# A change to a kernel

A Trainium2 kernel in Tile. Each change is traced through the code before it is run; then its result is given, and at the end why.

## The inputs

From the reference program:

~~~python
D_MODEL = 1024
BATCH = 1
SEQ = 2048
DEPTH = 1
CHUNK = 64
GROUP_W = 512
N_GROUPS = 3
D_MIX = N_GROUPS * GROUP_W
H_A = 4
DH_A = GROUP_W // H_A
CONV_K = 4
POOL_WINDOWS = (2, 4, 8, 16)
N_POOL = len(POOL_WINDOWS)
DC_B = GROUP_W // N_POOL
H_C = 4
DH_C = GROUP_W // H_C
N_MEM = 256
EPS = 1e-6
_SIZES = (2 * GROUP_W, GROUP_W, GROUP_W, GROUP_W, 2 * H_A, GROUP_W, GROUP_W, GROUP_W, GROUP_W)
N_IN = sum(_SIZES)
_OFFS = tuple(int(v) for v in np.cumsum(_SIZES)[:-1])
kernel_name = "hybrid_mlstm_pool_memattn_block"
_drawn_inputs = setup_inputs
def setup_inputs(seed: int = 0) -> dict:
    key = jax.random.key(seed)
    ks = jax.random.split(key, 16)
    nrm = jax.random.normal
    f32 = jnp.float32
    x = nrm(ks[0], (BATCH, SEQ, D_MODEL), f32)
    mem = nrm(ks[1], (BATCH, N_MEM, D_MODEL), f32)
    norm_g = 1.0 + 0.1 * nrm(ks[2], (DEPTH, D_MODEL), f32)
    w_in = nrm(ks[3], (DEPTH, D_MODEL, N_IN), f32) * D_MODEL ** -0.5
    b_i = 0.1 * nrm(ks[4], (DEPTH, H_A), f32)
    b_f = jnp.linspace(3.0, 6.0, H_A, dtype=f32)[None, :] + 0.1 * nrm(ks[5], (DEPTH, H_A), f32)
    b_gates = jnp.concatenate([b_i, b_f], axis=-1)
    conv_w = nrm(ks[6], (DEPTH, CONV_K, 2 * GROUP_W), f32) * CONV_K ** -0.5
    conv_b = 0.02 * nrm(ks[7], (DEPTH, 2 * GROUP_W), f32)
    mlstm_norm_g = 1.0 + 0.1 * nrm(ks[8], (DEPTH, GROUP_W), f32)
    pool_w = nrm(ks[9], (DEPTH, N_POOL, DC_B, DC_B), f32) * DC_B ** -0.5
    pool_scale = 1.0 + 0.1 * nrm(ks[10], (DEPTH, GROUP_W), f32)
    mem_norm_g = 1.0 + 0.1 * nrm(ks[11], (DEPTH, D_MODEL), f32)
    w_mem_kv = nrm(ks[12], (DEPTH, D_MODEL, 2 * GROUP_W), f32) * D_MODEL ** -0.5
    w_out = nrm(ks[13], (DEPTH, D_MIX, D_MODEL), f32) * D_MIX ** -0.5
    final_norm_g = 1.0 + 0.1 * nrm(ks[14], (D_MODEL,), f32)
    return {"x": x, "mem": mem, "norm_g": norm_g, "w_in": w_in, "b_gates": b_gates,
            "conv_w": conv_w, "conv_b": conv_b, "mlstm_norm_g": mlstm_norm_g,
            "pool_w": pool_w, "pool_scale": pool_scale, "mem_norm_g": mem_norm_g,
            "w_mem_kv": w_mem_kv, "w_out": w_out, "final_norm_g": final_norm_g}
def setup_inputs(seed=0):
    import zlib
    import numpy as np
    out = dict(_drawn_inputs(seed))
    spreads = {}
    factors = {'conv_b': 24.902, 'mem_norm_g': 8.0, 'mlstm_norm_g': 4.166, 'pool_scale': 4.37}
    for name, (base, spread) in spreads.items():
        noise = np.random.default_rng([zlib.crc32(name.encode()), seed]).standard_normal(out[name].shape)
        drawn = base * np.exp(spread * noise) if base else spread * noise
        out[name] = __import__('jax').numpy.asarray(drawn.astype(out[name].dtype))
    for name, factor in factors.items():
        out[name] = (out[name] * factor).astype(out[name].dtype)
    return out
~~~

## The kernel

This version passes the check below. Parts that the changes do not touch are left out, as marked.

~~~python
import math
from contextlib import ExitStack
import numpy as np
import concourse.bacc as bacc
import concourse.bass as bass
import concourse.tile as tile
from concourse import mybir
from concourse.bass_utils import run_bass_kernel_spmd
from concourse.masks import make_identity
F32 = mybir.dt.float32
F32R = mybir.dt.float32r
AF = mybir.ActivationFunctionType
ALU = mybir.AluOpType
AX = mybir.AxisListType
P = 128
SEQ = 2048
D = 1024
KD = D // P
NB = 4
BW = SEQ // NB
NT = SEQ // P
H = 4
GW = 512
NMEM = 256
MT = NMEM // P
KO = 3 * GW // P
WINS = (2, 4, 8, 16)
EPS = 1e-6
TOKW = (256, 256, 256, 256, 256, 264)
BIG = 1e30
SC = 1.0 / math.sqrt(P)
C_NG, C_MG, C_CW, C_CB, C_OG, C_RAT, NCOL = 0, 8, 16, 48, 56, 64, 128
def hybrid_block(tc, xT, xn, memT, wch, wtok, wtokg, wkm, wvm, wo, pw, cols, bg, gf, out):
    nc = tc.nc
    V, A, G, T = nc.vector, nc.scalar, nc.gpsimd, nc.tensor
    dma = nc.sync.dma_start
    NC_ = NT * H
    def r32(t):
        return t.bitcast(F32)
    now = [0]
    due = []
    def later(n, fn):
        due.append((now[0] + n, fn))
    def tick():
        now[0] += 1
        ready = [f for t, f in due if t <= now[0]]
        due[:] = [(t, f) for t, f in due if t > now[0]]
        for f in ready:
            f()
    def flush():
        while due:
            tick()
    def pool(name, bufs=1, side="left"):
        cm = tc.tile_pool(name=name, bufs=bufs, side=side, reuse_waits="tile")
        return cm, cm.__enter__()
    def close(cm):
        cm.__exit__(None, None, None)
    with ExitStack() as outer:
        cp = outer.enter_context(tc.tile_pool(name="cp", bufs=1))
        dp = outer.enter_context(tc.tile_pool(name="dp", bufs=1, space=bass.MemoryType.DRAM))
        ps = outer.enter_context(tc.tile_pool(name="ps", bufs=2, space=bass.MemoryType.PSUM))
# ... lines 62 to 68 stand in the diff
        mask = const([P, P], "mask")
        mhalf = const([P, 4], "mhalf")
        bgb = const([P, 8], "bgb")
        rt = const([P, NT], "rt")
        rm = const([P, MT], "rm")
        gat = const([P, NT, 8], "gat")
        tcols = const([P, 3, NC_], "tcols")
        decay = const([P, NC_], "decay")
        halo = const([P, 8, 4], "halo")
        d_qk = [dp.tile([P, 4, 8, P], F32, name=f"d_qk{b}", tag=f"d_qk{b}") for b in range(NB)]
        d_y = [dp.tile([P, 4, 8, P], F32, name=f"d_y{b}", tag=f"d_y{b}") for b in range(NB)]
# ... lines 80 to 86 stand in the diff
        make_identity(nc, ident)
        G.memset(mask, 0.0)
# ... lines 89 to 116 stand in the diff
            T.matmul(po, al, bh, start=False, stop=last)
        def rsqrt_mean(dst, src, w, n):
            ms = small([P, 16], "ms")
            V.tensor_scalar(ms[:, :w], src, 1.0 / n, EPS, ALU.mult, ALU.add)
            G.tensor_tensor(dst, ms[:, :w], mhalf[:, :w], ALU.pow)
        def sum_rows(acc, w):
            pr = bank([P, 4], "aux")
            for i in range(w):
                T.matmul(pr[:, i:i + 1], acc[:, i * P:(i + 1) * P], ones[:, 0:1], start=True, stop=True)
            return pr
        def diag(src_cols, w):
            dg = misc([P, 4, P], "dg")
            for i in range(w):
                V.tensor_scalar(dg[:, i], ident, src_cols[:, i:i + 1], None, ALU.mult)
            return dg
        def bcast_rows(dst, dg, w):
            pb = bank([P, 4, P], "aux")
            T.matmul(pb[:, :w], ones, dg[:, :w], start=True, stop=True)
            A.activation(dst, pb[:, :w].rearrange("p a b -> p (a b)"), AF.Copy)
        wshape = [P, KD, P]
# ... lines 137 to 143 stand in the diff
                proj_k(pp, W, b, k)
                if k == 3:
                    tick()
# ... lines 147 to 193 stand in the diff
                if k == 2 and prev is not None:
# ... lines 195 to 217 stand in the diff
        vml = kp.tile([P, MT, GW], F32R, name="vml", tag="k3")
        dma(bgb, bg.partition_broadcast(P))
        def tev(name, w=256):
            return misc([P, w], name, tag="tev", bufs=2)
        mh, ml = [], []
        pvm = [bank([P, GW], "pt") for _ in range(MT)]
        def mem_load():
            macc = tev("macc")
            for i in range(4):
                mh.append(misc([P, 2, NMEM], f"mh{i}", F32R))
                ml.append(misc([P, 2, NMEM], f"ml{i}", F32R))
                raw = misc([P, 2, NMEM], "mraw")
                dma(raw, memT[2 * i:2 * i + 2].rearrange("k p m -> p k m"))
                for q in range(2):
                    k = 2 * i + q
                    g = col[:, C_MG + k:C_MG + k + 1]
                    A.activation(mh[i][:, q], raw[:, q], AF.Copy, scale=g)
                    V.scalar_tensor_tensor(ml[i][:, q], raw[:, q], g, r32(mh[i][:, q]), ALU.mult, ALU.subtract)
                    if k == 0:
                        V.tensor_tensor(macc, raw[:, q], raw[:, q], ALU.mult)
                    else:
                        V.tensor_tensor(raw[:, q], raw[:, q], raw[:, q], ALU.mult)
                        V.tensor_tensor(macc, macc, raw[:, q], ALU.add)
            def norm():
                rsqrt_mean(rm, sum_rows(macc, MT)[:, :MT], MT, D)
                dg = diag(rm, MT)
                later(2, lambda: bcast_rows(rmb, dg, MT))
            later(1, norm)
        def mem_k(h):
            W = load_w(wkm[h], wshape, V)
            def go():
                pp = bank([P, NMEM], "aux")
# ... lines 250 to 256 left out
        def mem_v(q):
            W = load_w(wvm[q], [P, 2, GW], V)
            def go():
                for i in range(MT):
                    for kk in range(2):
                        k = 2 * q + kk
                        sl = slice(i * P, (i + 1) * P)
# ... lines 264 to 271 left out
        def gate_stats():
# ... lines 273 to 294 left out
            def s1():
                for dst, t in ((igT, igc), (lfT, lf)):
                    pt = bank([NC_, P], "aux")
# ... lines 298 to 302 left out
            def s2():
                pt = bank([1, 2, NC_], "aux")
                T.matmul(pt[:, 0], bT[:, P - 1:P], ident[:NC_, :NC_], start=True, stop=True)
                T.matmul(pt[:, 1], cm[:, P - 1:P], ident[:NC_, :NC_], start=True, stop=True)
                V.tensor_copy(rows[:, 0:2], pt)
                V.tensor_tensor(gm, gm, bL, ALU.add)
                V.memset(mp_[:, 0:H], 0.0)
                for h in range(H):
                    s = lambda r: r.rearrange("p (c h) -> p h c", h=H)[:, h]
                    V.tensor_tensor_scan(s(mn), s(bL), s(gm), 0.0, ALU.add, ALU.max)
                V.tensor_copy(mp_[:, H:], mn[:, :NC_ - H])
                V.tensor_tensor(dc, bL, mp_, ALU.add)
                V.tensor_tensor(dc, dc, mn, ALU.subtract)
            def s3():
                pt = bank([P, NC_], "aux")
                T.matmul(pt, ones[0:1], dc, start=True, stop=True)
                A.activation(decay, pt, AF.Exp)
                pt = bank([NC_, 1], "aux")
                T.matmul(pt, mp_, ones[0:1, 0:1], start=True, stop=True)
                V.tensor_copy(mpc[:NC_], pt)
                V.tensor_scalar(Am, cm, mpc[:NC_], None, ALU.max)
                A.activation(Em, Am, AF.Exp, scale=-1.0, bias=mpc[:NC_])
                V.tensor_scalar(nal[:NC_], Am[:, P - 1:P], -1.0, None, ALU.mult)
                A.activation(wT, aT, AF.Exp, bias=nal[:NC_])
                V.tensor_tensor(fl, Am, bT, ALU.add)
                A.activation(fl, fl, AF.Exp, scale=-1.0)
                V.tensor_scalar(fl, fl, math.sqrt(P), None, ALU.mult)
                dma(d_a, Am)
                dma(d_e, Em)
            def s4():
                pt = bank([P, 3, NC_], "aux")
                for i, t in enumerate((aT, wT, fl)):
                    T.transpose(pt[:, i], t, ident[:NC_, :NC_])
# ... lines 336 to 379 stand in the diff
                zs.append(z)
                tick()
            return zs
        def emit_y(slot, b, pp, z):
# ... lines 384 to 424 stand in the diff
            qh = misc([P, BW], "qh", F32R)
            ql = misc([P, BW], "ql", F32R)
            A.activation(qh, q, AF.Copy)
            V.tensor_tensor(ql, q, r32(qh), ALU.subtract)
            pes, pts, tt = [], [], []
            def scores(half):
                pS = bank([P, 2, NMEM], "aux")
                for i in range(2):
                    sl = slice((2 * half + i) * P, (2 * half + i + 1) * P)
                    mm3(pS[:, i], qh[:, sl], ql[:, sl], kmh[:, h], kml[:, h], True, True)
                nm = small([P, 2], "nmx")
                V.tensor_reduce(nm, pS, AX.X, ALU.max)
                V.tensor_scalar(nm, nm, -SC, None, ALU.mult)
                pe = misc([P, 2, NMEM], "pe")
                sm = small([P, 2], "smx")
                for i in range(2):
                    A.activation(pe[:, i], pS[:, i], AF.Exp, scale=SC, bias=nm[:, i:i + 1], accum_out=sm[:, i:i + 1])
                V.reciprocal(sm, sm)
                for i in range(2):
                    V.tensor_scalar(pe[:, i], pe[:, i], sm[:, i:i + 1], None, ALU.mult)
                pes.append(pe)
            def transposes(half):
                if half == 0:
                    pts.extend(bank([P, BW], "pt") for _ in range(MT))
                for m in range(MT):
                    for i in range(2):
                        o = (2 * half + i) * P
                        T.transpose(pts[m][:, o:o + P], pes[half][:, i, m * P:(m + 1) * P], ident)
                if half == 1:
                    for m in range(MT):
                        th = misc([P, BW], "th", F32R)
                        tl = misc([P, BW], "tl", F32R)
                        A.activation(th, pts[m], AF.Copy)
# ... lines 458 to 464 stand in the diff
                emit_y(4 + h, b, po, z)
            later(1, lambda: scores(0))
            later(2, lambda: scores(1))
# ... lines 468 to 537 stand in the diff
            dma(qk, d_qk[b][:, cc])
            Ab = st([P, H, P], "Ab")
            dma(Ab, d_a[hs].partition_broadcast(P))
# ... lines 541 to 546 stand in the diff
            dma(gz.rearrange("p a h d -> p (a h d)"), d_tok[c][:, GW:3 * GW])
            loaded[c] = qk, Ab, Eb, vt, gz
        def cell(c):
            qk, Ab, Eb, vt, gz = loaded.pop(c)
            hs = slice(c * H, (c + 1) * H)
            G.tensor_tensor(Ab, Ab, mask.unsqueeze(1).to_broadcast([P, H, P]), ALU.add)
            Dm = st([P, H, P], "Dm")
            for h in range(H):
                A.activation(Dm[:, h], Ab[:, h], AF.Exp, scale=-1.0, bias=aS[:, c * H + h:c * H + h + 1])
# ... lines 556 to 562 stand in the diff
                pS = bank([P, H, P], "aux")
                for h in range(H):
                    T.matmul(pS[:, h], qk[:, H + h], qk[:, h], start=True, stop=True)
                V.tensor_tensor(Dm, pS, Dm, ALU.mult)
            def s_kt():
                pK = bank([P, H, P], "aux")
                for h in range(H):
                    T.transpose(pK[:, h], qk[:, H + h], ident)
                V.tensor_tensor(kw, pK, wS[:, hs].unsqueeze(2).to_broadcast([P, H, P]), ALU.mult)
            def s_num(half):
                pN.append(bank([P, 2, 256], "pt"))
                for i in range(2):
                    h = 2 * half + i
                    if c > 0:
                        T.matmul(pN[half][:, i, 0:P + 1], Eb[:, h], Co[:, h], start=True, stop=False)
                    T.matmul(pN[half][:, i, 0:P + 1], Dm[:, h], vt[:, h], start=c == 0, stop=True)
            def s_kv(half):
                pC = bank([P, 2, 256], "aux")
                for i in range(2):
                    T.matmul(pC[:, i, 0:P + 1], kw[:, 2 * half + i], vt[:, 2 * half + i], start=True, stop=True)
                for i in range(2):
                    h = 2 * half + i
                    if c == 0:
                        V.tensor_copy(Cw[:, h], pC[:, i, 0:P + 1])
                    else:
                        V.scalar_tensor_tensor(Cw[:, h], Co[:, h], decay[:, c * H + h:c * H + h + 1],
                                               pC[:, i, 0:P + 1], ALU.mult, ALU.add)
            def s_h():
                rec = st([P, H], "rec")
# ... lines 592 to 599 left out
                sq = st([P, P], "sq")
                for h in range(H):
                    V.scalar_tensor_tensor(hh[:, h], pN[h // 2][:, h % 2, 0:P], rec[:, h:h + 1], gz[:, 0, h], ALU.mult, ALU.mult)
                    A.activation(sq, hh[:, h], AF.Square, accum_out=ss[:, h:h + 1])
                V.tensor_scalar(ss, ss, 1.0 / P, EPS, ALU.mult, ALU.add)
                G.tensor_tensor(ss, ss, mhalf[:, 0:H], ALU.pow)
                for h in range(H):
                    V.scalar_tensor_tensor(hh[:, h], hh[:, h], ss[:, h:h + 1], gz[:, 1, h], ALU.mult, ALU.mult)
            def s_y():
                pY = bank([P, H, P], "aux")
                for h in range(H):
                    T.transpose(pY[:, h], hh[:, h], ident)
                yh = st([P, H, P], "yah", F32R)
                yl = st([P, H, P], "yal", F32R)
                A.activation(yh, pY, AF.Copy)
                V.tensor_tensor(yl, pY, r32(yh), ALU.subtract)
                yas[c] = yh, yl
            later(1, s_scores)
            if c < NT - 1:
                later(2, s_kt)
            def nums():
                s_num(0)
                s_num(1)
                s_h()
            later(3, nums)
            if c < NT - 1:
                later(4, lambda: s_kv(0))
                later(5, lambda: s_kv(1))
            later(13, s_y)
# ... lines 629 to 657 stand in the diff
                    tick()
                for i in range(8, KO):
                    out_k(c, i, yas[c])
                    tick()
            else:
                flush()
                for n in range(2):
                    for i in range(8, KO):
# ... lines 666 to 672 stand in the diff
    win, wkv, wout = f("w_in")[0], f("w_mem_kv")[0], f("w_out")[0]
    cc = np.ascontiguousarray
    def chtile(w, c0):
        return w[:, c0:c0 + P].reshape(KD, P, P).transpose(1, 0, 2).reshape(P, D)
    chs = [j * P for j in range(8)] + [o + j * P for o in (2568, 3080, 3592, 4104) for j in range(4)]
    wch = np.stack([chtile(win, c) for c in chs]).reshape(24, P, KD, P)
    def moving(w, nk):
        kk = w.shape[0] // P // nk
        return w.reshape(kk, nk, P, w.shape[1]).transpose(0, 2, 1, 3).reshape(kk, P, nk * w.shape[1])
    wtok = np.stack([moving(win[:, 1024 + 256 * n:1280 + 256 * n], 4) for n in range(5)])
    wtokg = moving(win[:, 2304:2568], 4)
    wkm = np.stack([chtile(wkv, h * P) for h in range(H)]).reshape(H, P, KD, P)
    wvm = moving(wkv[:, GW:], 2).reshape(4, P, 2, GW)
    tr = lambda v, n: v.reshape(n, P).T
    ratio = np.array([[w / min(t + 1, w) for t in range(16)] for w in WINS], x.dtype).reshape(1, 64)
    cols = np.concatenate([
        tr(f("norm_g")[0], KD), tr(f("mem_norm_g")[0], KD),
        f("conv_w")[0].reshape(4, 8, P).transpose(2, 1, 0).reshape(P, 32), tr(f("conv_b")[0], 8),
        tr(f("mlstm_norm_g")[0], 4), tr(f("pool_scale")[0], 4), np.broadcast_to(ratio, (P, 64))], axis=1)
    pw = f("pool_w")[0].transpose(1, 0, 2)
    return {
        "xT": cc(x.T.reshape(KD, P, SEQ)), "xn": cc(x), "memT": cc(mem.T.reshape(KD, P, NMEM)),
        "wch": cc(wch), "wtok": cc(wtok), "wtokg": cc(wtokg), "wkm": cc(wkm), "wvm": cc(wvm),
        "wo": cc(wout.reshape(KO, P, D)), "pw": cc(pw), "cols": cc(cols),
        "bg": cc(f("b_gates")[0]), "gf": cc(f("final_norm_g")),
    }
def kernel(**inputs):
    arrays = {f"in_{n}_dram": a for n, a in _layout(inputs).items()}
# ... lines 701 to 707 stand in the diff
~~~

## The check

Each version is built for the chip and then run in the instruction-level simulator with its race detector on. The run must end, and the outputs must be finite and agree with the reference within bounds. A version can fail by a data race, a semaphore race, a deadlock, NaN or inf, wrong values, a read of memory that it has not written, or a refusal by the build. The simulator fills memory that was never written with NaN and refuses most reads of bytes that still belong to an earlier tile. Tile gives a tile its slot at its first write; tiles of one tag take their slots in the order in which the code first writes them, while other ready work may be reordered; a deadlock over slots is found when the kernel is built.

## Change 1, to the kernel above

~~~diff
--- before.py
+++ after.py
@@ -62,7 +62,7 @@
         def const(shape, name, dtype=F32):
             return cp.tile(shape, dtype, name=name, tag=name)
         def bank(shape, tag):
-            return ps.tile(list(shape), F32, name=tag, tag=tag, bufs=4 if tag == "mm" else 2)
+            return ps.tile(list(shape), F32, name=tag, tag=tag, bufs={"mm": 3, "pv": 1}.get(tag, 2))
         col = const([P, NCOL], "col")
         ident = const([P, P], "ident")
         ones = const([P, P], "ones")
@@ -80,7 +80,6 @@
         d_tok = [dp.tile([P, 3 * GW], F32, name=f"d_t{t}", tag=f"d_t{t}") for t in range(NT)]
         d_a = dp.tile([NC_, P], F32, name="d_a", tag="d_a")
         d_e = dp.tile([NC_, P], F32, name="d_e", tag="d_e")
-        dma(col, cols)
         V.memset(ones, 1.0)
         V.memset(mhalf, -0.5)
         V.memset(halo, 0.0)
@@ -89,28 +88,35 @@
         G.affine_select(out=mask, in_=mask, compare_op=ALU.is_ge, fill=BIG, base=0,
                         pattern=[[1, P]], channel_multiplier=-1)
         xcm, xp = pool("xp", side="right")
-        xh = [xp.tile([P, SEQ], F32R, name=f"xh{k}", tag=f"xh{k}") for k in range(KD)]
-        xl = [xp.tile([P, SEQ], F32R, name=f"xl{k}", tag=f"xl{k}") for k in range(KD)]
+        xs = [[xp.tile([P, 2, BW], F32R, name=f"x{b}_{k}", tag=f"x{b * KD + k}") for k in range(KD)] for b in range(NB)]
         bcm, bp = pool("bp")
         rbc = bp.tile([P, SEQ], F32, name="rbc", tag="rbc")
         rmb = bp.tile([P, NMEM], F32, name="rmb", tag="rmb")
         pwh = bp.tile([P, 4, P], F32R, name="pwh", tag="pwh")
         pwl = bp.tile([P, 4, P], F32R, name="pwl", tag="pwl")
         pools = {}
-        def misc(shape, name, dtype=F32, tag="m", bufs=None):
+        TAGS = {
+            "xr": ("xr", 4), "sq": ("sq", 2), "dg": ("dg", 1), "text": ("text", 2), "cacc": ("cacc", 2),
+            "mraw": ("mraw", 1),
+            "q": ("q", 1), "qh": ("qh", 2), "ql": ("ql", 2), "pe": ("pe", 4), "th": ("th", 2), "tl": ("tl", 2), "y": ("y", 2),
+            "p": ("q", 1), "phi": ("qh", 2), "plo": ("ql", 2), "usum": ("pe", 4), "uext": ("th", 2), "pwr": ("y", 2),
+        }
+        def misc(shape, name, dtype=F32, tag=None, bufs=None):
+            if tag is None:
+                tag, bufs = TAGS.get(name.rstrip("0123456789"), ("m", None))
             return pools["m"].tile(shape, dtype, name=name, tag=tag, bufs=bufs)
         def small(shape, name):
             return pools["m"].tile(shape, F32, name=name, tag="s" + "_".join(map(str, shape)), bufs=4)
-        def split(raw, shape, lo_eng, name="w"):
-            hi = pools["w"].tile(shape, F32R, name="whi", tag="whi")
-            lo = pools["w"].tile(shape, F32R, name="wlo", tag="wlo")
+        def split(raw, shape, lo_eng, wp):
+            hi = wp.tile(shape, F32R, name="whi", tag="whi")
+            lo = wp.tile(shape, F32R, name="wlo", tag="wlo")
             A.activation(hi, raw, AF.Copy)
             lo_eng.tensor_tensor(lo, raw, r32(hi), ALU.subtract)
             return hi, lo
-        def load_w(src, shape, lo_eng):
-            raw = pools["w"].tile(shape, F32, name="wraw", tag="wraw", bufs=1)
+        def load_w(src, shape, lo_eng, wp=None):
+            raw = wb.tile(shape, F32, name="wraw", tag="wraw", bufs=1)
             dma(raw, src)
-            return split(raw, shape, lo_eng)
+            return split(raw, shape, lo_eng, wp or wb)
         def mm3(po, ah, al, bh, bl, first, last):
             T.matmul(po, ah, bh, start=first, stop=False)
             T.matmul(po, ah, bl, start=False, stop=False)
@@ -137,7 +143,7 @@
         def blk(b):
             return slice(b * BW, (b + 1) * BW)
         def proj_k(pp, W, b, k):
-            mm3(pp, W[0][:, k], W[1][:, k], xh[k][:, blk(b)], xl[k][:, blk(b)], k == 0, k == KD - 1)
+            mm3(pp, W[0][:, k], W[1][:, k], xs[b][k][:, 0], xs[b][k][:, 1], k == 0, k == KD - 1)
         def proj(W, b):
             pp = bank([P, BW], "mm")
             for k in range(KD):
@@ -147,47 +153,67 @@
             return pp
         def evac_qk(j, b, pp):
             t = misc([P, BW + 4], "text")
-            V.tensor_copy(t[:, 0:3], halo[:, j, 0:3])
+            G.tensor_copy(t[:, 0:3], halo[:, j, 0:3])
             V.tensor_tensor(t[:, 3:BW + 3], pp, rbc[:, blk(b)], ALU.mult)
-            V.tensor_copy(halo[:, j, 0:3], t[:, BW:BW + 3])
+            G.tensor_copy(halo[:, j, 0:3], t[:, BW:BW + 3])
             w = lambda i: col[:, C_CW + 4 * j + i:C_CW + 4 * j + i + 1]
             c = misc([P, BW], "cacc")
-            V.tensor_scalar(c, t[:, 3:BW + 3], w(3), col[:, C_CB + j:C_CB + j + 1], ALU.mult, ALU.add)
+            if j < NG0:
+                V.tensor_scalar(c, t[:, 3:BW + 3], w(3), col[:, C_CB + j:C_CB + j + 1], ALU.mult, ALU.add)
+            else:
+                A.activation(c, t[:, 3:BW + 3], AF.Identity, scale=w(3), bias=col[:, C_CB + j:C_CB + j + 1])
             for i in (2, 1, 0):
                 V.scalar_tensor_tensor(c, t[:, i:i + BW], w(i), c, ALU.mult, ALU.add)
             A.activation(c, c, AF.Silu)
-            dma(d_qk[b][:, :, j, :], c.rearrange("p (a b) -> p a b", a=4))
+            nc.scalar.dma_start(d_qk[b][:, :, j, :], c.rearrange("p (a b) -> p a b", a=4))
         kcm, kp = pool("kp")
-        wcm, pools["w"] = pool("wa", 4)
+        wcm, wb = pool("wb", 2)
+        acm, wa = pool("wa", 2)
         mcm, pools["m"] = pool("m0", 12)
         NG0 = 3
         def load_x(b, k, acc):
             xr = misc([P, BW], "xr")
             dma(xr, xT[k, :, blk(b)])
             g = col[:, C_NG + k:C_NG + k + 1]
-            A.activation(xh[k][:, blk(b)], xr, AF.Copy, scale=g)
-            V.scalar_tensor_tensor(xl[k][:, blk(b)], xr, g, r32(xh[k][:, blk(b)]), ALU.mult, ALU.subtract)
+            xt = xs[b][k]
+            A.activation(xt[:, 0], xr, AF.Copy, scale=g)
+            V.scalar_tensor_tensor(xt[:, 1], xr, g, r32(xt[:, 0]), ALU.mult, ALU.subtract)
             if k == 0:
                 A.activation(acc, xr, AF.Square)
             else:
                 sq = misc([P, BW], "sq")
-                A.activation(sq, xr, AF.Square)
+                if k % 4 == 3:
+                    V.tensor_tensor(sq, xr, xr, ALU.mult)
+                else:
+                    A.activation(sq, xr, AF.Square)
                 G.tensor_tensor(acc, acc, sq, ALU.add)
         w0 = []
-        accs = {0: misc([P, BW], "acc")}
+        for j in range(NG0):
+            wp = wb if j < 2 else wa
+            raw = kp.tile(wshape, F32, name=f"w0raw{j}", tag=f"k{j}")
+            hi = wp.tile(wshape, F32R, name="whi", tag="whi")
+            lo = wp.tile(wshape, F32R, name="wlo", tag="wlo")
+            w0.append((hi, lo, raw))
+        def prep_w0(j, half):
+            hi, lo, raw = w0[j]
+            sl = slice(4 * half, 4 * half + 4)
+            dma(raw[:, sl], wch[j, :, sl])
+            A.activation(hi[:, sl], raw[:, sl], AF.Copy)
+            V.tensor_tensor(lo[:, sl], raw[:, sl], r32(hi[:, sl]), ALU.subtract)
+        acc2 = kp.tile([P, 2, BW], F32, name="acc2", tag="k3")
+        accs = [acc2[:, b % 2] for b in range(NB)]
+        prep_w0(0, 0)
+        dma(col, cols)
         for k in range(KD):
-            if k < NG0:
-                raw = kp.tile(wshape, F32, name=f"w0raw{k}", tag=f"k{k}")
-                dma(raw, wch[k])
-                w0.append(split(raw, wshape, V))
             load_x(0, k, accs[0])
+            if k < 5:
+                prep_w0(*((1, 0), (2, 0), (0, 1), (1, 1), (2, 1))[k])
         prev = None
         for b in range(NB):
-            if b + 1 < NB:
-                accs[b + 1] = misc([P, BW], "acc")
+            if b == 0:
                 for k in range(KD):
-                    load_x(b + 1, k, accs[b + 1])
-            pps = [bank([P, BW], "mm"), bank([P, BW], "pt" if b % 2 else "mm"), bank([P, BW], "pt" if b % 2 else "mm")]
+                    load_x(1, k, accs[1])
+            pps = [bank([P, BW], t) for t in (("pt", "pt", "pv") if b % 2 else ("mm", "mm", "mm"))]
             for k in range(KD):
                 for W, pp in zip(w0, pps):
                     proj_k(pp, W, b, k)
@@ -195,23 +221,36 @@
                     bcast_rows(rbc[:, blk(b - 1)], prev[0], 4)
                     for j, pp in enumerate(prev[1]):
                         evac_qk(j, b - 1, pp)
+                        if b + 1 < NB:
+                            for kk in ((0, 1, 2), (3, 4, 5), (6, 7))[j]:
+                                load_x(b + 1, kk, accs[b + 1])
             pr = sum_rows(accs[b], 4)
             rsqrt_mean(rt[:, 4 * b:4 * b + 4], pr, 4, D)
             prev = diag(rt[:, 4 * b:4 * b + 4], 4), pps
-        W = load_w(wch[NG0], wshape, G)
+            if b == 1:
+                nextW = load_w(wch[NG0], wshape, G, wa)
+        W = nextW
         for b in range(NB):
             pp = proj(W, b)
+            if b == 1:
+                nextW = load_w(wch[NG0 + 1], wshape, G)
             if b == 0:
                 bcast_rows(rbc[:, blk(NB - 1)], prev[0], 4)
                 for j, qq in enumerate(prev[1]):
                     evac_qk(j, NB - 1, qq)
             evac_qk(NG0, b, pp)
+        def load_tok(n, wp):
+            w = TOKW[n]
+            src = wtokg if w == 264 else wtok[n]
+            return [load_w(src[q].rearrange("p (k w) -> p k w", k=4), [P, 4, w], (G, V)[q], wp) for q in range(2)]
         for j in range(NG0 + 1, 8):
-            W = load_w(wch[j], wshape, G)
+            W = nextW
             for b in range(NB):
                 evac_qk(j, b, proj(W, b))
+                if b == 1:
+                    nextW = load_w(wch[j + 1], wshape, G, wb if j < 5 else wa) if j < 7 else load_tok(0, wb)
         close(mcm)
-        mcm, pools["m"] = pool("m1", 10)
+        mcm, pools["m"] = pool("m1", 8)
         kmh = kp.tile([P, H, NMEM], F32R, name="kmh", tag="k0")
         kml = kp.tile([P, H, NMEM], F32R, name="kml", tag="k1")
         vmh = kp.tile([P, MT, GW], F32R, name="vmh", tag="k2")
@@ -336,44 +375,55 @@
                 V.tensor_copy(tcols, pt)
             for i, f in enumerate((s1, s2, s3, s4)):
                 later(3 * i + 3, f)
-        for n in (0, 5, 1, 2, 3, 4):
+        order = (0, 5, 1, 2, 3, 4)
+        for idx, n in enumerate(order):
             w = TOKW[n]
-            src = wtokg if w == 264 else wtok[n]
-            Ws = [load_w(src[q].rearrange("p (k w) -> p k w", k=4), [P, 4, w], (G, V)[q]) for q in range(2)]
-            if n == 0:
-                mem_load()
+            Ws = nextW
             for t in range(NT):
                 pp = bank([P, w], "mm")
-                sl = slice(t * P, (t + 1) * P)
+                sl = slice(t % 4 * P, (t % 4 + 1) * P)
                 for k in range(KD):
                     W = Ws[k // 4]
-                    mm3(pp, xh[k][:, sl], xl[k][:, sl], W[0][:, k % 4], W[1][:, k % 4], k == 0, k == KD - 1)
+                    xt = xs[t // 4][k]
+                    mm3(pp, xt[:, 0, sl], xt[:, 1, sl], W[0][:, k % 4], W[1][:, k % 4], k == 0, k == KD - 1)
                 ev = tev("tev")
                 A.activation(ev, pp[:, :256], (AF.Copy, AF.Sigmoid, AF.Silu)[n // 2], scale=rt[:, t:t + 1])
-                dma(d_tok[t][:, n * 256:(n + 1) * 256], ev)
+                nc.scalar.dma_start(d_tok[t][:, n * 256:(n + 1) * 256], ev)
                 if w == 264:
                     V.scalar_tensor_tensor(gat[:, t], pp[:, 256:264], rt[:, t:t + 1], bgb, ALU.mult, ALU.add)
                 tick()
-                if n == 0 and 2 <= t < 10:
+                if idx == 0 and t == 4:
+                    mem_load()
+                if idx == 1 and 2 <= t < 10:
                     if t % 2 == 0:
                         mem_k(t // 2 - 1)
                     else:
                         mem_v(t // 2 - 1)
+                if t == 12:
+                    nextW = load_tok(order[idx + 1], (wa, wb)[idx % 2]) if idx < 5 else load_w(wch[20], wshape, G)
             if w == 264:
                 gate_stats()
         flush()
         close(mcm)
-        close(wcm)
+        close(acm)
         mcm, pools["m"] = pool("m2", 15)
-        wcm, pools["w"] = pool("wb", 2)
+        wseq = [wch[i + h] for h in range(4) for i in (20, 16)] + [wch[i + g] for g in (3, 2, 1, 0) for i in (12, 8)]
+        wseq = iter(wseq[1:])
+        wnext = [nextW]
+        def prefetch():
+            src = next(wseq, None)
+            wnext.append(load_w(src, wshape, G) if src is not None else None)
         pwr = misc([P, 4, P], "pwr")
         dma(pwr, pw)
         A.activation(pwh, pwr, AF.Copy)
         V.tensor_tensor(pwl, pwr, r32(pwh), ALU.subtract)
-        def gate(W, nm):
+        def gate(nm):
             zs = []
+            W = wnext.pop(0)
             for b in range(NB):
                 pp = proj(W, b)
+                if b == 1:
+                    prefetch()
                 z = misc([P, BW], nm, tag="z", bufs=5)
                 V.tensor_tensor(z, pp, rbc[:, blk(b)], ALU.mult)
                 A.activation(z, z, AF.Silu)
@@ -384,41 +434,34 @@
             y = misc([P, BW], "y")
             V.tensor_tensor(y, pp, z, ALU.mult)
             dma(d_y[b][:, :, slot, :], y.rearrange("p (a b) -> p a b", a=4))
-        HL = 15
-        uhalo = const([P, 16], "uhalo")
-        for g, win in enumerate(WINS):
-            zs = gate(load_w(wch[12 + g], wshape, G), "zb")
-            W = load_w(wch[8 + g], wshape, G)
-            for b in range(NB):
-                pp = proj(W, b)
-                u = misc([P, BW + 16], "uext")
-                if b == 0:
-                    G.memset(u[:, 0:HL], 0.0)
-                else:
-                    G.tensor_copy(u[:, 0:HL], uhalo[:, 0:HL])
-                V.tensor_tensor(u[:, HL:HL + BW], pp, rbc[:, blk(b)], ALU.mult)
-                if b + 1 < NB:
-                    G.tensor_copy(uhalo[:, 0:HL], u[:, BW:BW + HL])
-                src, step = u, 1
-                while step < win:
-                    s = misc([P, BW + 16], "usum")
-                    o = HL - (win - 2 * step)
-                    G.tensor_tensor(s[:, o:HL + BW], src[:, o:HL + BW], src[:, o - step:HL + BW - step], ALU.add)
-                    src, step = s, 2 * step
-                if b == 0:
-                    V.tensor_tensor(src[:, HL:HL + 16], src[:, HL:HL + 16], col[:, C_RAT + 16 * g:C_RAT + 16 * g + 16], ALU.mult)
-                p = misc([P, BW], "p")
-                V.scalar_tensor_tensor(p, src[:, HL:HL + BW], 1.0 / win, u[:, HL:HL + BW], ALU.mult, ALU.subtract)
-                phi = misc([P, BW], "phi", F32R)
-                plo = misc([P, BW], "plo", F32R)
-                A.activation(phi, p, AF.Copy)
-                V.tensor_tensor(plo, p, r32(phi), ALU.subtract)
-                def pool_mm(g=g, b=b, phi=phi, plo=plo, z=zs[b]):
-                    py = bank([P, BW], "aux")
-                    mm3(py, pwh[:, g], pwl[:, g], phi, plo, True, True)
-                    emit_y(g, b, py, z)
-                later(4, pool_mm)
-                tick()
+        korder = [8, 7, 9, 6, 10, 5, 11, 4, 0, 1, 2, 3]
+        woh, wol = {}, {}
+        def prep_wo(i):
+            k = korder[i]
+            if i < 8:
+                raw = wb.tile([P, D], F32, name="woraw", tag=("wraw", "whi", "wlo")[i % 3], bufs=1 if i % 3 == 0 else 2)
+            else:
+                raw = xp.tile([P, D], F32, name="woraw", tag=f"x{22 + i % 2}")
+            dma(raw, wo[k])
+            slot = 2 * i if i < 8 else 2 * i + 8
+            woh[k] = xp.tile([P, D], F32R, name=f"woh{k}", tag=f"x{slot}")
+            wol[k] = xp.tile([P, D], F32R, name=f"wol{k}", tag=f"x{slot + 1}")
+            if k >= 8:
+                A.activation(woh[k], raw, AF.Copy)
+                G.tensor_tensor(wol[k], raw, r32(woh[k]), ALU.subtract)
+            else:
+                g = col[:, C_OG + k:C_OG + k + 1]
+                A.activation(woh[k], raw, AF.Copy, scale=g)
+                V.scalar_tensor_tensor(wol[k], raw, g, r32(woh[k]), ALU.mult, ALU.subtract)
+        def load_y(c):
+            b, cc = divmod(c, 4)
+            yr = xp.tile([P, 8, P], F32, name="yr", tag="x16")
+            dma(yr, d_y[b][:, cc])
+            yh = xp.tile([P, 8, P], F32R, name="ybh", tag=f"x{17 + c % 2}")
+            yl = xp.tile([P, 8, P], F32R, name="ybl", tag=f"x{19 + c % 2}")
+            A.activation(yh, yr, AF.Copy)
+            G.tensor_tensor(yl, yr, r32(yh), ALU.subtract)
+            return yh, yl
         def attend(h, b, pp, z):
             q = misc([P, BW], "q")
             V.tensor_tensor(q, pp, rbc[:, blk(b)], ALU.mult)
@@ -458,7 +501,7 @@
                         V.tensor_tensor(tl, pts[m], r32(th), ALU.subtract)
                         tt.append((th, tl))
             def pv():
-                po = bank([P, BW], "mm")
+                po = bank([P, BW], "pv")
                 sl = slice(h * P, (h + 1) * P)
                 for m in range(MT):
                     mm3(po, vmh[:, m, sl], vml[:, m, sl], tt[m][0], tt[m][1], m == 0, m == MT - 1)
@@ -468,70 +511,91 @@
             later(3, lambda: transposes(0))
             later(4, lambda: transposes(1))
             later(5, pv)
+        ybs = {}
         for h in range(H):
-            zs = gate(load_w(wch[20 + h], wshape, G), "zc")
-            W = load_w(wch[16 + h], wshape, G)
+            zs = gate("zc")
+            W = wnext.pop(0)
             for b in range(NB):
                 attend(h, b, proj(W, b), zs[b])
-                if (h, b) != (H - 1, NB - 1):
-                    tick()
-        close(xcm)
-        ocm, op = pool("op", side="right")
-        woh = [op.tile([P, D], F32R, name=f"woh{k}", tag=f"woh{k}") for k in range(KO)]
-        wol = [op.tile([P, D], F32R, name=f"wol{k}", tag=f"wol{k}") for k in range(KO)]
-        gfb = op.tile([P, D], F32, name="gfb", tag="gfb")
-        korder = [8, 4, 9, 5, 10, 6, 11, 7, 0, 1, 2, 3]
-        def prep_wo(i):
-            k = korder[i]
-            raw = pools["w"].tile([P, D], F32, name="woraw", tag=("wraw", "whi", "wlo")[i % 3], bufs=1 if i % 3 == 0 else 2)
-            dma(raw, wo[k])
-            if k >= 8:
-                A.activation(woh[k], raw, AF.Copy)
-                G.tensor_tensor(wol[k], raw, r32(woh[k]), ALU.subtract)
-            else:
-                g = col[:, C_OG + k:C_OG + k + 1]
-                A.activation(woh[k], raw, AF.Copy, scale=g)
-                V.scalar_tensor_tensor(wol[k], raw, g, r32(woh[k]), ALU.mult, ALU.subtract)
-        def load_y(c):
-            b, cc = divmod(c, 4)
-            yr = op.tile([P, 8, P], F32, name="yr", tag="yr")
-            dma(yr, d_y[b][:, cc])
-            yh = op.tile([P, 8, P], F32R, name="ybh", tag="ybh", bufs=2)
-            yl = op.tile([P, 8, P], F32R, name="ybl", tag="ybl", bufs=2)
-            A.activation(yh, yr, AF.Copy)
-            G.tensor_tensor(yl, yr, r32(yh), ALU.subtract)
-            return yh, yl
+                if b == 1:
+                    prefetch()
+                tick()
         outs = {}
         def out_k(c, i, ys, cols_=(0, 1)):
             k = korder[i]
             yh, yl = (t[:, k - 4] if k >= 4 else t[:, k] for t in ys)
-            for p_, (l, w) in enumerate(((yh, woh[k]), (yh, wol[k]), (yl, woh[k]))):
-                for n in cols_:
-                    T.matmul(outs[c][n], l, w[:, n * 512:(n + 1) * 512], start=i == 0 and p_ == 0, stop=i == KO - 1 and p_ == 2)
-        ybs = {0: load_y(0)}
-        for i in range(KO):
-            prep_wo(i)
+            ops = ((yh, woh[k]), (yh, wol[k]), (yl, woh[k]))
+            seq = [(p_, n) for p_ in range(3) for n in cols_]
+            if i == 0:
+                seq.sort(key=lambda t: t[1])
+            for p_, n in seq:
+                l, w = ops[p_]
+                T.matmul(outs[c][n], l, w[:, n * 512:(n + 1) * 512], start=i == 0 and p_ == 0, stop=i == KO - 1 and p_ == 2)
+        HL = 15
+        uhalo = const([P, 16], "uhalo")
+        for g in (3, 2, 1, 0):
+            win = WINS[g]
+            zs = gate("zb")
+            W = wnext.pop(0)
+            for b in range(NB):
+                pp = proj(W, b)
+                if b == 1:
+                    prefetch()
+                u = misc([P, BW + 16], "uext")
+                if b == 0:
+                    G.memset(u[:, 0:HL], 0.0)
+                else:
+                    G.tensor_copy(u[:, 0:HL], uhalo[:, 0:HL])
+                V.tensor_tensor(u[:, HL:HL + BW], pp, rbc[:, blk(b)], ALU.mult)
+                if b + 1 < NB:
+                    G.tensor_copy(uhalo[:, 0:HL], u[:, BW:BW + HL])
+                src, step = u, 1
+                while step < win:
+                    s = misc([P, BW + 16], "usum")
+                    o = HL - (win - 2 * step)
+                    (G if step in (1, 4) else V).tensor_tensor(
+                        s[:, o:HL + BW], src[:, o:HL + BW], src[:, o - step:HL + BW - step], ALU.add)
+                    src, step = s, 2 * step
+                if b == 0:
+                    V.tensor_tensor(src[:, HL:HL + 16], src[:, HL:HL + 16], col[:, C_RAT + 16 * g:C_RAT + 16 * g + 16], ALU.mult)
+                p = misc([P, BW], "p")
+                V.scalar_tensor_tensor(p, src[:, HL:HL + BW], 1.0 / win, u[:, HL:HL + BW], ALU.mult, ALU.subtract)
+                phi = misc([P, BW], "phi", F32R)
+                plo = misc([P, BW], "plo", F32R)
+                A.activation(phi, p, AF.Copy)
+                V.tensor_tensor(plo, p, r32(phi), ALU.subtract)
+                def pool_mm(g=g, b=b, phi=phi, plo=plo, z=zs[b]):
+                    py = bank([P, BW], "pv")
+                    mm3(py, pwh[:, g], pwl[:, g], phi, plo, True, True)
+                    emit_y(g, b, py, z)
+                later(4, pool_mm)
+                if g == 0 and b < 2:
+                    for i in range(4 * b, 4 * b + 4):
+                        prep_wo(i)
+                if g == 0 and b == 3:
+                    ybs[0] = load_y(0)
+                if (g, b) != (0, NB - 1):
+                    tick()
+        ybs[1] = load_y(1)
+        gfb = xp.tile([P, D], F32, name="gfb", tag="x21")
         dma(gfb, gf.partition_broadcast(P))
         outs[0] = [bank([P, 512], "mm") for _ in range(2)]
         for i in range(8):
             out_k(0, i, ybs[0])
             tick()
         flush()
+        close(mcm)
         close(wcm)
-        close(mcm)
         close(kcm)
         close(bcm)
+        for i in range(8, KO):
+            prep_wo(i)
         scm, sp = pool("sp", 2)
-        NV = 3
-        vts = [sp.tile([P, H, P + 1], F32, name=f"vt{i}", tag=f"vt{i}", bufs=1) for i in range(NV)]
-        for t in vts:
-            G.memset(t[:, :, P:P + 1], 1.0)
-        Cn = [sp.tile([P, H, P + 1], F32, name=f"Cn{i}", tag=f"Cn{i}", bufs=1) for i in range(2)]
         aS, wS, fS = (tcols[:, i] for i in range(3))
         def st(shape, name, dtype=F32):
             return sp.tile(shape, dtype, name=name, tag=name)
         loaded, yas = {}, {}
-        def load_chunk(c):
+        def load_chunk(c, dma=nc.sync.dma_start):
             b, cc = divmod(c, 4)
             hs = slice(c * H, (c + 1) * H)
             qk = st([P, 8, P], "qk")
@@ -541,6 +605,9 @@
             Eb = st([P, H, P], "Eb")
             if c > 0:
                 dma(Eb, d_e[hs].partition_broadcast(P))
+            if c < NV:
+                vts.append(sp.tile([P, H, P + 1], F32, name=f"vt{c}", tag=f"vt{c}", bufs=1))
+                G.memset(vts[c][:, :, P:P + 1], 1.0)
             vt = vts[c % NV]
             dma(vt[:, :, 0:P], d_tok[c][:, 0:GW].rearrange("p (h d) -> p h d", h=H))
             gz = st([P, 2, H, P], "gz")
@@ -556,7 +623,7 @@
             if c > 0:
                 G.tensor_tensor(Eb, qk[:, 0:H], Eb, ALU.mult)
             Co, Cw = Cn[(c + 1) % 2], Cn[c % 2]
-            kw = st([P, H, P], "kw")
+            kw = sp.tile([P, H, P], F32, name="kw", tag="kw")
             hh = st([P, H, P], "hh")
             pN = []
             def s_scores():
@@ -629,29 +696,43 @@
         def finish(c, xr):
             xo = st([P, D], "xo")
             fs = st([P, 4], "fs")
+            last = c == NT - 1
+            if last:
+                xg = st([P, D], "qk")
             for n in range(2):
                 sl = slice(n * 512, (n + 1) * 512)
                 V.tensor_tensor(xo[:, sl], outs[c][n], xr[:, sl], ALU.add)
-                A.activation(xr[:, sl], xo[:, sl], AF.Square, accum_out=fs[:, n:n + 1])
-            V.tensor_tensor(fs[:, 2:3], fs[:, 0:1], fs[:, 1:2], ALU.add)
-            V.tensor_scalar(fs[:, 2:3], fs[:, 2:3], 1.0 / D, EPS, ALU.mult, ALU.add)
+                A.activation(xr[:, sl], xo[:, sl], AF.Square, scale=1.0 / math.sqrt(D), accum_out=fs[:, n:n + 1])
+                if last:
+                    V.tensor_tensor(xg[:, sl], xo[:, sl], gfb[:, sl], ALU.mult)
+            V.tensor_scalar(fs[:, 2:3], fs[:, 0:1], fs[:, 1:2], EPS, ALU.add, ALU.add)
             G.tensor_tensor(fs[:, 3:4], fs[:, 2:3], mhalf[:, 0:1], ALU.pow)
-            V.scalar_tensor_tensor(xo, xo, fs[:, 3:4], gfb, ALU.mult, ALU.mult)
-            dma(out[c * P:(c + 1) * P], xo)
+            if last:
+                for n in range(2):
+                    sl = slice(n * 512, (n + 1) * 512)
+                    V.tensor_scalar(xo[:, sl], xg[:, sl], fs[:, 3:4], None, ALU.mult)
+                    dma(out[c * P:(c + 1) * P, sl], xo[:, sl])
+            else:
+                V.scalar_tensor_tensor(xo, xo, fs[:, 3:4], gfb, ALU.mult, ALU.mult)
+                dma(out[c * P:(c + 1) * P], xo)
+        NV = 3
+        vts = []
         load_chunk(0)
         load_chunk(1)
+        Cn = [sp.tile([P, H, P + 1], F32, name=f"Cn{i}", tag=f"Cn{i}", bufs=1) for i in range(2)]
         cell(0)
         for c in range(NT):
             xr = st([P, D], "xr")
             dma(xr, xn[c * P:(c + 1) * P])
             if c + 1 < NT:
-                ybs[c + 1] = load_y(c + 1)
-                outs[c + 1] = [bank([P, 512], "mm") for _ in range(2)]
+                outs[c + 1] = [bank([P, 512], "pv" if n and c % 2 == 0 else "mm") for n in range(2)]
                 for i in range(8):
-                    if i == 4:
+                    if i == 0:
                         cell(c + 1)
                     out_k(c + 1, i, ybs[c + 1])
                     tick()
+                    if i == 1 and c + 2 < NT:
+                        ybs[c + 2] = load_y(c + 2)
                     if i == 5 and c + 2 < NT:
                         load_chunk(c + 2)
                 while c not in yas:
@@ -666,7 +747,7 @@
                         out_k(c, i, yas[c], (n,))
             finish(c, xr)
         close(scm)
-        close(ocm)
+        close(xcm)
 def _layout(inp):
     f = lambda n: np.asarray(inp[n])
     x, mem = f("x")[0], f("mem")[0]
@@ -701,7 +782,7 @@
     nc = bacc.Bacc("TRN2", target_bir_lowering=False, num_devices=1, dynamic_dma_scratch_size=1024)
     args = [nc.dram_tensor(n, a.shape, mybir.dt.from_np(a.dtype), kind="ExternalInput").ap() for n, a in arrays.items()]
     out = nc.dram_tensor("out_0_dram", (SEQ, D), F32, kind="ExternalOutput").ap()
-    with tile.TileContext(nc) as tc:
+    with tile.TileContext(nc, schedule_with_timeline_sim=True) as tc:
         hybrid_block(tc, *args, out)
     r = run_bass_kernel_spmd(nc, [arrays], core_ids=[0])
     return r.results[0]["out_0_dram"].reshape(1, SEQ, D)
~~~

### Trace

1. Hunks in order.
- `bank`: PSUM tags become mm 3, pv 1, pt 2, aux 2.
- `dma(col, cols)` moves behind `prep_w0(0, 0)`.
- `xh`/`xl` become `xs[b][k]`, tags x0..x31, 4096 bytes each; `misc` gets `TAGS`; `load_w` takes a pool.
- `proj_k` reads `xs`.
- `evac_qk` shifts work to G and A; pools `wb`, `wa`; `prep_w0`; `acc2` on k3.
- `load_x(b + 1)` moves into the evacuation; weights are prefetched as `nextW`; m1 has 8 slots.
- Token loop: `mem_load` at idx 0, `mem_k`/`mem_v` at idx 1; `wseq`.
- `prep_wo` and `load_y` reuse x tags; new `korder`.
- `pv` uses bank pv.
- Attention runs before pooling; closes are reordered.
- `vts` is created in `load_chunk`; `kw` is spelled out.
- `finish` is rescaled; `cell(c + 1)` moves from `i == 4` to `i == 0`; `load_y` runs two ahead.
- Closing `xcm`; scheduler option.

2. PSUM. 3 + 1 + 2 + 2 = 8 banks. First stage: b=0 and b=2 take mm×3, b=1 and b=3 take pt, pt, pv. Block b−1 is evacuated at `k == 2` of block b, so b=2 finds b=0's banks released. Last stage: `outs[0]` mm,mm; `outs[1]` mm,pv; `outs[2]` mm,mm. Any adjacent pair needs three mm and one pv, and `finish(c)` precedes the first write of `outs[c + 2]`. No cycle.

3. Start-up. The first reader of `col` is `load_x(0, 0)`, after the DMA. `prep_w0` covers (0,0), (1,0), (2,0), (0,1), (1,1), (2,1), which is all six halves. Does `load_x(b + 1)` spoil `accs[b - 1]`, the same half of `acc2`? `sum_rows(accs[b - 1])` was issued at the end of trip b−1, and `k == 0` overwrites with `Square`. The kk sets cover 0..7.

4. Weight slots, two per tag and pool. wb holds w0[0], w0[1], then wch4, wch5, then both tiles of token group 0. wa holds w0[2], wch3, wch6, wch7. Each load replaces a weight whose projections are already issued. In the token loop idx 0 runs from wb and loads group 5 into wa. Idx 1 runs from wa, so wb is free for `mem_k`/`mem_v`. Then the pools alternate, idx 5 runs from wa and loads wch20 into wb, and `close(acm)` is safe. `wseq` gives 20,16,21,17,… then 15,11,14,10,…, matching gate then value for g = 3,2,1,0. Pools close in reverse order of opening.

5. m1. `mh0..3` and `ml0..3` fall to tag m and fill its 8 slots; `mraw` and `dg` have their own tags. The tiles of `mem_k`, `mem_v` and `gate_stats` are in lines left out.

6. m2 tags. Each block costs two ticks. For `attend` at T: `th`/`tl` (2 slots) are written at T+4, read at T+5 and next written at T+6. `qh` is last read at T+2; `pe` has 4 slots for 2 per block. In pooling, `later(4, pool_mm)` for block b fires at the tick inside `proj` of b+2, before `phi` of b+2 needs that `qh` slot. `usum` for win 16 starts at o=1 and reads from column 0, then o=3 reads from column 1, which is written.

7. Reuse of x tags. At g=0, b=0 `prep_wo(0..3)` takes x0..x7, which is `xs[0]`, after its last `proj`. At b=1 it takes x8..x15. `load_y(0)` at b=3 takes x16, x17, x19 of `xs[2]`, also finished. i=8..11 take x24..x31 with raws on x22/x23, and `gfb` is x21. Is `d_y[0]` complete for `load_y(0)`? Slot 0 is emitted by `pool_mm(0, 0)` during `proj` of b=2, and chunks 0 and 1 both read `d_y[0]`. `ybs[c + 2]` shares its tag with `ybs[c]`, whose readers were issued in trip c−1. In `korder`, k=7,6,5,4 map to slots 3..0 and k=8..11 to slots 4..7, as emitted.

8. SBUF bytes per partition, m2 phase. xp 131072, bp 13312, kp 16384 and cp about 3936 give 164704. wb is 5×4224 = 21120. m2 is q 2048, qh 4096, ql 4096, pe 8448, th 4224, tl 4096, y 4096, z 10240 and small 128, together 41472. The total is 227296, 64 bytes above the old layout. The Trainium skill's page "SBUF — State Buffer" gives 224 KiB active, 229376 bytes; taking the 1024 of scratch as bytes per partition leaves 228352. It fits. The m0 phase comes to about 225600.

9. Operands. `G.tensor_copy` touches `t` and `halo`, both in SBUF. The `nc.scalar` DMAs are F32 to F32 with no cast. In `finish`, the sum of (x/√D)² over both halves plus EPS equals the old mean. `xg` on tag qk finds chunk 14's slot free. Column P of `vts[c]` is set before `s_num` reads it.

10. The moved `cell(c + 1)`. After `flush()`, let `now` be T. `cell(0)` queues scores at T+1, `s_kt` at T+2, `nums` at T+3 and `s_kv(0)`, `s_kv(1)` at T+4, T+5. Does a tick fall before `cell(1)`? Trip c=0 runs `xr = st(...)`, a DMA and the `outs[1]` allocation, then `if i == 0: cell(c + 1)`. The first `tick()` follows `out_k(1, 0, ...)`. So `cell(1)` also runs at T, and its `nums` is due at T+3.

11. What it reads. For c=1, `Co, Cw = Cn[(c + 1) % 2], Cn[c % 2]` gives `Co = Cn[0]`, and `s_num` issues `T.matmul(pN[half][:, i, 0:P + 1], Eb[:, h], Co[:, h], start=True, stop=False)`. The first writer of `Cn[0]` is `V.tensor_copy(Cw[:, h], pC[:, i, 0:P + 1])` in `s_kv` of cell 0, traced at T+4 and T+5. No printed line writes `Cn` earlier. The old code called `cell(1)` at T+4, which put the read at T+7, after both writes. Now the read is traced before the write, so no dependency makes it wait for the data. `sp` opens on space that bp, kp, wb and m2 have just released, so the bytes belong to earlier tiles or were never written.

12. Later trips. `s_y` of cells 0 and 1 fires at T+13, and `cell(2)` starts at T+17, after `s_kv` of cell 1 at T+4 and T+5, each queued behind cell 0's half. Trips c = 1 to 14, the later ones that start a cell, last 12 ticks or more, so each `Co` is written first. `hh`, `Dm` and `kw` have two slots for the two simultaneous cells, and `s_h` of cell 0 releases the pt banks, so no slot cycle arises. Only chunk 1 is hit.

13. Weighing. Steps 2 to 9 close on the printed lines; step 5 leaves unseen tiles in m1 unjudged. The read of `Cn[0]` before its first write is fixed by the trace order and holds on every schedule. The simulator should stop at that matmul as a read of unwritten or foreign bytes. NaN in the rows of chunk 1, or a refusal at build, are the less likely forms of the same fault.

Verdict before the run: it reads memory that it has not written, or goes out of bounds (chance of passing: 3 in 100).

### Result

The version read memory that it had not written, or went out of bounds.

~~~text
RuntimeError: Attempt to read data for sbuf tensor Cn0_8199 (id: 884) accessed memory that's potentially conflicting with
  - vml_1676 (line 257, 
~~~

## Trying a fix

Step 11 found this fault: `Cn0_8199`, read for chunk 1, still lies on bytes of `vml_1676`, a tile of the closed `kp`; the message is cut after `line 257`. The repair has to put `nums` of cell 1 after both `s_kv` halves of cell 0.

~~~diff
--- before.py
+++ after.py
@@ -728,5 +728,5 @@
                 outs[c + 1] = [bank([P, 512], "pv" if n and c % 2 == 0 else "mm") for n in range(2)]
                 for i in range(8):
-                    if i == 0:
+                    if i == (0 if c else 4):
                         cell(c + 1)
                     out_k(c + 1, i, ybs[c + 1])
~~~

`cell(1)` now starts at T+4, so its `nums` comes at T+7, after `s_kv` of cell 0 at T+4 and T+5. `load_chunk(2)` comes at T+6, after the last uses of chunk 0. Trip 0 still ends at T+17, where `cell(2)` starts at `i == 0`, after the writes of cell 1 at T+8 and T+9. No tile is added. The risk left is a value error or race that the stopped run hid. Chance of passing: 88 in 100.

The patched version passed the check.

The patch cures the fault: `cell(1)` starts at T+4 again. The run confirms that no second fault shows in this version, which was not run on a chip; hunks were not tested apart. Trip 0 gives up the earlier `cell(c + 1)`, while later trips keep it. By the printed ticks `i == 2` would also order these lines (not run): both callbacks then fall due at T+5, and `due` keeps the order of queueing.

## Why change 1 failed

Tile takes its dependencies from the trace order, and by the code `later(n, fn)` counts ticks from its call. Carried state therefore has to have its `s_kv` traced before the next cell's `nums`. In the kernel before the change `i == 4` protected these lines.

A chip would be harmed too (not run): the matmul would take leftover bytes for the state, so output rows 128 to 255 would be wrong.

The trace in hindsight. Steps 10 and 11 decided it, by the real cause. Step 8 is false: "wb is 5×4224 = 21120". The 264-wide group's `whi`/`wlo` go to `wa`; only `wraw` is 4224, so wb is 4224 + 4×4096 = 20608. The total is 226784, not "227296", 448 bytes below the old layout rather than "64 bytes above"; m0 is about 225056, not "225600". Step 8 guessed the scratch size per partition, and step 5 rested on left-out lines. The failing run got past the build, which settles space and slot cycles there, and its message settles step 11's open choice: the bytes were those of an earlier tile.

To carry over. When a call that queues work through `later`/`tick` is moved earlier, count ticks for the first trip separately. Check that the queued read of carried state (`Co`) falls after the previous call's queued write (`Cw`), since a prologue call may have no ticks behind it.
